# A change to a kernel

A Trainium2 kernel in Tile. Each change is traced through the code before it is run; then its result is given, and at the end why.

## The inputs

From the reference program:

~~~python
D_MODEL = 1024
BATCH = 1
SEQ = 1024
DEPTH = 2
N_MIXERS = 2
N_CONV_LAYERS = (DEPTH + 1) // 2
N_ATTN_LAYERS = DEPTH // 2
WIDTH = D_MODEL
N_PROJ = 4
CONV_K = 3
N_DIFF_HEADS = 8
HEAD_DIM = 64
V_DIM = 2 * HEAD_DIM
N_MAPS = 2 * N_DIFF_HEADS
NUM_BUCKETS = 32
MAX_EXACT = NUM_BUCKETS // 2
REL_MAX_DIST = 128
Q_BLOCK = 128
RMS_EPS = 1e-6
kernel_name = "hybrid_shortconv_diffattn_trunk"
_drawn_inputs = setup_inputs
def setup_inputs(seed: int = 0) -> dict:
    key = jax.random.key(seed)
    ks = jax.random.split(key, 13)
    f32 = jnp.float32
    x = jax.random.normal(ks[0], (BATCH, SEQ, D_MODEL), f32)
    norm_g = 1.0 + 0.02 * jax.random.normal(ks[1], (DEPTH, D_MODEL), f32)
    w_in = jax.random.normal(ks[2], (DEPTH, D_MODEL, N_PROJ * WIDTH), f32) * D_MODEL ** -0.5
    w_out = jax.random.normal(ks[3], (DEPTH, WIDTH, D_MODEL), f32) * WIDTH ** -0.5
    conv_w = jax.random.normal(ks[4], (N_CONV_LAYERS, WIDTH, CONV_K), f32) * CONV_K ** -0.5
    lambda_q1 = 0.1 * jax.random.normal(ks[5], (N_ATTN_LAYERS, HEAD_DIM), f32)
    lambda_k1 = 0.1 * jax.random.normal(ks[6], (N_ATTN_LAYERS, HEAD_DIM), f32)
    lambda_q2 = 0.1 * jax.random.normal(ks[7], (N_ATTN_LAYERS, HEAD_DIM), f32)
    lambda_k2 = 0.1 * jax.random.normal(ks[8], (N_ATTN_LAYERS, HEAD_DIM), f32)
    subln_g = 1.0 + 0.02 * jax.random.normal(ks[9], (N_ATTN_LAYERS, V_DIM), f32)
    rel_bias = 0.5 * jax.random.normal(ks[10], (NUM_BUCKETS, N_MAPS), f32)
    final_g = 1.0 + 0.02 * jax.random.normal(ks[11], (D_MODEL,), f32)
    return {"x": x, "norm_g": norm_g, "w_in": w_in, "w_out": w_out, "conv_w": conv_w,
            "lambda_q1": lambda_q1, "lambda_k1": lambda_k1, "lambda_q2": lambda_q2,
            "lambda_k2": lambda_k2, "subln_g": subln_g, "rel_bias": rel_bias,
            "final_g": final_g}
def setup_inputs(seed=0):
    import zlib
    import numpy as np
    out = dict(_drawn_inputs(seed))
    spreads = {}
    factors = {'lambda_q1': 64.0,
     'lambda_q2': 3.051,
     'lambda_k2': 4.731,
     'subln_g': 21.768,
     'final_g': 8.003}
    for name, (base, spread) in spreads.items():
        noise = np.random.default_rng([zlib.crc32(name.encode()), seed]).standard_normal(out[name].shape)
        drawn = base * np.exp(spread * noise) if base else spread * noise
        out[name] = __import__('jax').numpy.asarray(drawn.astype(out[name].dtype))
    for name, factor in factors.items():
        out[name] = (out[name] * factor).astype(out[name].dtype)
    return out
~~~

## The kernel

This version passes the check below.

~~~python
import math
from contextlib import ExitStack
import numpy as np
import concourse.bass as bass
import concourse.tile as tile
from concourse import mybir
from concourse._compat import with_exitstack
from concourse.masks import make_identity
F32 = mybir.dt.float32
F32R = mybir.dt.float32r
F16 = mybir.dt.float16
BF16 = mybir.dt.bfloat16
I32 = mybir.dt.int32
AF = mybir.ActivationFunctionType
ALU = mybir.AluOpType
AX = mybir.AxisListType.X
PSUM = bass.MemoryType.PSUM
DRAM = bass.MemoryType.DRAM
P = 128
D = 1024
S = 1024
KC = D // P
NH = 8
HD = 64
NMAPS = 16
NBUCK = 32
EPS = 1e-6
LAM_INIT = 0.8 - 0.6 * math.exp(-0.3)
MASK = -3.0e38
STRIP = 384
class Ring:
    def __init__(self, pool, tags):
        self.pool, self.tags, self.n = pool, tags, 0
    def tile(self, shape, dtype, name):
        tag = self.tags[self.n % len(self.tags)]
        self.n += 1
        return self.pool.tile(shape, dtype, tag=tag, name=name)
@with_exitstack
def trunk(ctx: ExitStack, tc: tile.TileContext, a: dict, out: bass.AP):
    nc = tc.nc
    V, A, G, T = nc.vector, nc.scalar, nc.gpsimd, nc.tensor
    dma = nc.sync.dma_start
    def f(t):
        return t.bitcast(F32)
    const = ctx.enter_context(tc.tile_pool(name="const", bufs=1))
    xp = ctx.enter_context(tc.tile_pool(name="xp", bufs=KC))
    wp = ctx.enter_context(tc.tile_pool(name="wp", bufs=1))
    sl = ctx.enter_context(tc.tile_pool(name="sl", bufs=1))
    sm = ctx.enter_context(tc.tile_pool(name="sm", bufs=1))
    dram = ctx.enter_context(tc.tile_pool(name="dram", bufs=1, space=DRAM))
    psm = ctx.enter_context(tc.tile_pool(name="psm", bufs=3, space=PSUM))
    pss = ctx.enter_context(tc.tile_pool(name="pss", bufs=2, space=PSUM))
    psa = ctx.enter_context(tc.tile_pool(name="psa", bufs=1, space=PSUM))
    WARM = 10
    def ring(name, n):
        return Ring(sl, [f"{name}{i}" for i in range(n)])
    r_k, r_q, r_v, r_z = ring("k", 4), ring("q", 5), ring("v", 4), ring("z", 2)
    r_p1, r_p2, r_w = ring("pa", 5), ring("pb", 3), ring("w", 1)
    y_tags = r_k.tags + r_q.tags + r_v.tags + r_p2.tags
    free = r_z.tags + r_p1.tags + r_w.tags
    g_sb = const.tile([P, 2, KC], F32, name="g_sb")
    dma(out=g_sb, in_=a["norm_g"])
    ident = const.tile([P, P], F32, name="ident")
    ones_r = const.tile([P, P], F32R, name="ones_r")
    ones = f(ones_r)
    ones16 = const.tile([P, 1], BF16, name="ones16")
    neghalf = const.tile([P, KC], F32, name="neghalf")
    cw = const.tile([P, KC, 3], F32, name="cw")
    fg = const.tile([P, KC], F32, name="fg")
    gsub = const.tile([P, 1], F32, name="gsub")
    rcol = const.tile([P, KC], F32, name="rcol")
    r_bc = const.tile([P, S], F32, name="r_bc")
    def constants():
        make_identity(nc, ident)
        V.memset(neghalf, 1.0)
        V.tensor_copy(out=ones_r, in_=neghalf[:, 0:1].to_broadcast([P, P]))
        V.memset(ones16, 1.0)
        V.memset(neghalf, -0.5)
        dma(out=cw, in_=a["conv_w"])
        V.tensor_scalar(out=cw, in0=cw, scalar1=0.5, scalar2=None, op0=ALU.mult)
        dma(out=fg, in_=a["final_g"])
        dma(out=gsub, in_=a["subln_g"])
        V.tensor_scalar(out=gsub, in0=gsub, scalar1=0.5 * (1.0 - LAM_INIT), scalar2=None, op0=ALU.mult)
    zero = sl.tile([P, 512], F16, tag=free[0], name="zero")
    V.memset(zero, 0.0)
    warm = psa.tile([P, 512], F32, tag="av", name="warm")
    for i in range(WARM):
        T.matmul(warm, lhsT=zero[:, :P], rhs=zero, start=True, stop=True)
    def unit(src, dst=None, raw=None, gain=None):
        wr = wp.tile([P, D], F32, tag="wr", bufs=1, name="wr") if raw is None else raw
        dma(out=wr, in_=src)
        wh, wl = dst or [wp.tile([P, D], F32R, tag=t, bufs=2, name=t) for t in ("wh", "wl")]
        with tc.high_priority():
            if gain is None:
                A.activation(out=wh, in_=wr, func=AF.Copy)
                G.tensor_tensor(out=wl, in0=wr, in1=f(wh), op=ALU.subtract)
            else:
                A.activation(out=wh, in_=wr, func=AF.Copy, scale=gain)
                V.scalar_tensor_tensor(out=wl, in0=wr, scalar=gain, in1=f(wh), op0=ALU.mult, op1=ALU.subtract)
        return wh, wl
    def mm3(ps, wh, wl, rh, rl, ranges, ks=range(KC)):
        for k in ks:
            s = slice(k * P, (k + 1) * P)
            for w, r in ((wh, rh), (wh, rl), (wl, rh)):
                for o, t, n in ranges:
                    T.matmul(ps[:, o:o + n], lhsT=w[:, s], rhs=r[k][:, t:t + n],
                             start=(k == 0 and r is rh and w is wh), stop=(k == KC - 1 and w is wl))
    HALF = (slice(0, 512), slice(512, 1024))
    FULL = ((0, 0, 512), (512, 512, 512))
    def new_x():
        xh = [xp.tile([P, S], F32R, tag="xh", name=f"xh{k}") for k in range(KC)]
        xl = [xp.tile([P, S], F32R, tag="xl", name=f"xl{k}") for k in range(KC)]
        return xh, xl
    def bf16_parts(sq, r1, r2, engs):
        def upper(t):
            return t.bitcast(BF16).rearrange("p (n two) -> p n two", two=2)[:, :, 1]
        engs[0].tensor_tensor(out=r1, in0=sq, in1=upper(sq), op=ALU.subtract)
        engs[1].tensor_tensor(out=r2, in0=r1, in1=upper(r1), op=ALU.subtract)
        return upper(sq), upper(r1), r2
    def col_sums(parts, n):
        cps = psa.tile([P, 512], F32, tag="av", name="cps")
        one = ones[:, 0:1] if parts[0].dtype == F32 else ones16
        for b in range(n):
            for i, part in enumerate(parts):
                T.matmul(cps[:, b:b + 1], lhsT=part[:, b * P:(b + 1) * P], rhs=one,
                         start=(i == 0), stop=(i == len(parts) - 1))
        return cps[:, :n]
    def norm_cols(sqs, n, rdst, tmp=None):
        if tmp:
            for sq in sqs[1:]:
                V.tensor_tensor(out=sqs[0], in0=sqs[0], in1=sq, op=ALU.add)
            sqs = bf16_parts(sqs[0], *tmp, (V, V))
        cps = col_sums(sqs, n)
        ms = const.tile([P, KC], F32, tag="ms", bufs=1, name="ms")
        V.tensor_scalar(out=ms[:, :n], in0=cps, scalar1=1.0 / D, scalar2=EPS, op0=ALU.mult, op1=ALU.add)
        G.tensor_tensor(out=rdst, in0=ms[:, :n], in1=neghalf[:, :n], op=ALU.pow)
    def spread(r, tiles, eng):
        n = r.shape[-1]
        rh = const.tile([P, 2, 4], F32R, tag="rh", bufs=2, name="rh")
        rh, rl = rh[:, 0, :n], rh[:, 1, :n]
        eng.tensor_copy(out=rh, in_=r)
        eng.tensor_tensor(out=rl, in0=r, in1=f(rh), op=ALU.subtract)
        for src, dg in zip((rh, rl), tiles):
            eng.tensor_tensor(out=dg, in0=ident.unsqueeze(1).to_broadcast([P, n, P]),
                              in1=f(src).unsqueeze(2).to_broadcast([P, n, P]), op=ALU.mult)
    def rows(tiles, n, at=None):
        pool, tag = at or (psa, "av")
        bps = pool.tile([P, 512], F32, tag=tag, name="bps")
        for i, dg in enumerate(tiles):
            T.matmul(bps[:, :n * P], lhsT=ones_r, rhs=dg.rearrange("p a b -> p (a b)"), start=(i == 0), stop=(i == 1))
        return bps[:, :n * P]
    def norm_rows(rsrc, dst, n, tags):
        for b0 in range(0, n, 4):
            nb = min(4, n - b0)
            dgs = sl.tile([P, 2, nb, P], F32R, tag=tags[b0 // 4 % len(tags)], name="dg")
            dgs = dgs[:, 0], dgs[:, 1]
            spread(rsrc[:, b0:b0 + nb], dgs, V)
            bps = rows(dgs, nb, (psm, "mm") if b0 else None)
            if dst is not None:
                A.activation(out=dst[:, b0 * P:(b0 + nb) * P], in_=bps, func=AF.Copy)
        return bps
    x2d = dram.tile([KC, P, S], F32, name="x2d")
    rrd = dram.tile([NH, 2, 512], F32, name="rrd")
    yd = dram.tile([NH, 2, P, 512], F32, name="yd")
    stripd = dram.tile([NMAPS, STRIP], F32, name="stripd")
    t_r2, t_acc, t_sq, t_v, t_xr, t_t = free[0], free[1], free[2], free[3], free[4:6], free[6:8]
    r_xr, r_t = Ring(sl, t_xr), Ring(sl, t_t)
    xh, xl = new_x()
    w3 = [(sl.tile([P, D], F32R, tag=y_tags[7 + 3 * u], name="w3h"),
           sl.tile([P, D], F32R, tag=y_tags[8 + 3 * u], name="w3l"),
           sl.tile([P, D], F32, tag=y_tags[9 + 3 * u], name="w3r")) for u in range(3)]
    ps3 = [[(pss.tile([P, 1024], F32, tag="sc", name="big"), FULL)],
           [(pss.tile([P, 1024], F32, tag="sc", name="big"), FULL)],
           [(psm.tile([P, 512], F32, tag="mm", name="mm"), ((0, 0, 512),)),
            (psm.tile([P, 512], F32, tag="mm", name="mm"), ((0, 512, 512),))]]
    acc = sl.tile([P, S], F32, tag=t_acc, name="acc")
    xrs = {}
    def pieces(k):
        return HALF if k == 0 else (slice(0, S),)
    def load_x(k):
        xrs[k] = r_xr.tile([P, S], F32, name="xr")
        for s in pieces(k):
            dma(out=xrs[k][:, s], in_=a["xT"][k][:, s])
    def split_x(k):
        xr = xrs.pop(k)
        for s in pieces(k):
            V.tensor_scalar(out=xh[k][:, s], in0=xr[:, s], scalar1=g_sb[:, 0, k:k + 1], scalar2=None, op0=ALU.mult)
            V.scalar_tensor_tensor(out=xl[k][:, s], in0=xr[:, s], scalar=g_sb[:, 0, k:k + 1], in1=f(xh[k])[:, s],
                                   op0=ALU.mult, op1=ALU.subtract)
        if k == 0:
            A.activation(out=acc, in_=xr, func=AF.Square)
            return
        sq = sl.tile([P, S], F32, tag=t_sq, name="sq")
        A.activation(out=sq, in_=xr, func=AF.Square)
        G.tensor_tensor(out=acc, in0=acc, in1=sq, op=ALU.add)
    for k2 in range(0, KC, 2):
        s2 = slice(k2 * P, (k2 + 2) * P)
        for u, (wh, wl, wr) in enumerate(w3):
            dma(out=wr[:, s2], in_=a["w_in0"][u][:, s2])
            if u == 0:
                load_x(k2)
        load_x(k2 + 1)
        for u, (wh, wl, wr) in enumerate(w3):
            A.activation(out=wh[:, s2], in_=wr[:, s2], func=AF.Copy)
            G.tensor_tensor(out=wl[:, s2], in0=wr[:, s2], in1=f(wh)[:, s2], op=ALU.subtract)
        for k in (k2, k2 + 1):
            split_x(k)
            for (wh, wl, _), pts in zip(w3, ps3):
                for pt, rng in pts:
                    mm3(pt, wh, wl, xh, xl, rng, ks=(k,))
        if k2 == 0:
            constants()
    with tc.high_priority(offset=100):
        norm_cols([acc], KC, rcol, (r_xr.tile([P, S], F32, name="r1"), r_xr.tile([P, S], BF16, name="r2")))
        norm_rows(rcol, r_bc, KC, [t_acc, t_xr[0]])
    r2 = sl.tile([P, S], F32, tag=t_r2, name="r2")
    V.tensor_tensor(out=r2, in0=r_bc, in1=r_bc, op=ALU.mult)
    yh = [sl.tile([P, S], F32R, tag=y_tags[2 * k], name=f"yh{k}") for k in range(KC)]
    yl = [sl.tile([P, S], F32R, tag=y_tags[2 * k + 1], name=f"yl{k}") for k in range(KC)]
    for c in range(KC):
        ps = {}
        for gi, gname in enumerate("cuzb"):
            if c == 0 and gi < 3:
                ps[gname] = [pt[:, o:o + 512] for pt, rng in ps3[gi] for o, _, _ in rng]
            else:
                wh, wl = unit(a["w_in0"][4 * c + gi])
                pt = pss.tile([P, 1024], F32, tag="sc", name="big")
                mm3(pt, wh, wl, xh, xl, FULL)
                ps[gname] = [pt[:, s] for s in HALF]
            if gname == "c":
                crs = []
                for i, s in enumerate(HALF):
                    cr = sm.tile([P, 512], F32, tag="hi", bufs=2, name="cr")
                    if c == 0:
                        A.activation(out=cr, in_=ps["c"][i], func=AF.Copy)
                    else:
                        V.tensor_tensor(out=cr, in0=ps["c"][i], in1=r2[:, s], op=ALU.mult)
                    crs.append(cr)
            elif gname == "u":
                v = sl.tile([P, S], F32, tag=t_v, name="v")
                for i, s in enumerate(HALF):
                    V.tensor_tensor(out=v[:, s], in0=ps["u"][i], in1=crs[i], op=ALU.mult)
                if c == 0:
                    V.tensor_tensor(out=v, in0=v, in1=r2, op=ALU.mult)
                t = r_t.tile([P, S], F32, name="t")
                G.tensor_scalar(out=t, in0=v, scalar1=cw[:, c, 2:3], scalar2=0.0, op0=ALU.mult, op1=ALU.add)
                for j in (1, 2):
                    V.scalar_tensor_tensor(out=t[:, j:], in0=v[:, :S - j], scalar=cw[:, c, 2 - j:3 - j],
                                           in1=t[:, j:], op0=ALU.mult, op1=ALU.add)
            elif gname == "z":
                zs = []
                for i, s in enumerate(HALF):
                    zr = sm.tile([P, 512], F32, tag="lo", bufs=2, name="zr")
                    V.tensor_tensor(out=zr, in0=ps["z"][i], in1=r_bc[:, s], op=ALU.mult)
                    th = sm.tile([P, 512], F32, tag=("dgh", "dgl")[i], name="th")
                    A.activation(out=th, in_=zr, func=AF.Tanh, scale=0.5)
                    V.scalar_tensor_tensor(out=th, in0=th, scalar=1.0, in1=zr, op0=ALU.add, op1=ALU.mult)
                    G.tensor_tensor(out=th, in0=th, in1=r_bc[:, s], op=ALU.mult)
                    zs.append(th)
                for i, s in enumerate(HALF):
                    G.tensor_tensor(out=t[:, s], in0=t[:, s], in1=zs[i], op=ALU.mult)
            else:
                for i, s in enumerate(HALF):
                    V.tensor_tensor(out=t[:, s], in0=ps["b"][i], in1=t[:, s], op=ALU.mult)
                A.activation(out=yh[c], in_=t, func=AF.Copy)
                V.tensor_tensor(out=yl[c], in0=t, in1=f(yh[c]), op=ALU.subtract)
    rb = sl.tile([NBUCK, NMAPS], F32, tag=t_r2, name="rb")
    dma(out=rb, in_=a["rel_bias"])
    oh = sl.tile([NBUCK, 256], F32, tag=t_sq, name="oh")
    dma(out=oh, in_=a["onehot"])
    bias_ps = psa.tile([P, 512], F32, tag="av", name="bias_ps")
    T.matmul(bias_ps[:NMAPS, :256], lhsT=rb, rhs=oh, start=True, stop=True)
    strip = sl.tile([NMAPS, STRIP], F32, tag=t_v, name="strip")
    V.memset(strip[:, :P - 1], MASK)
    V.tensor_copy(out=strip[:, P - 1:P + 255], in_=bias_ps[:NMAPS, :256])
    V.memset(strip[:, P + 255:], 0.0)
    dma(out=stripd, in_=strip)
    lq = sl.tile([P, 4, HD], F32, tag=t_r2, name="lq")
    dma(out=lq, in_=a["lam"].unsqueeze(0).partition_broadcast(P))
    lp = sl.tile([P, 2, HD], F32, tag=t_v, name="lp")
    V.tensor_tensor(out=lp, in0=lq[:, 0:4:2, :], in1=lq[:, 1:4:2, :], op=ALU.mult)
    ls = const.tile([P, 2], F32, name="ls")
    V.reduce_sum(out=ls, in_=lp, axis=AX)
    le = const.tile([P, 2], F32, name="le")
    A.activation(out=le, in_=ls, func=AF.Exp)
    lam = const.tile([P, 1], F32, name="lam")
    V.tensor_tensor(out=lam, in0=le[:, 0:1], in1=le[:, 1:2], op=ALU.subtract)
    V.tensor_scalar(out=lam, in0=lam, scalar1=LAM_INIT, scalar2=None, op0=ALU.add)
    lab = const.tile([P, 1], F32, name="lab")
    V.scalar_tensor_tensor(out=lab, in0=lam, scalar=-1.0, in1=lam, op0=ALU.mult, op1=ALU.max)
    V.tensor_scalar(out=lab, in0=lab, scalar1=1.0, scalar2=None, op0=ALU.add)
    V.reciprocal(out=lab, in_=lab)
    cc = const.tile([P, 1], F32, name="cc")
    V.tensor_scalar(out=cc, in0=lab, scalar1=2.0 ** 14, scalar2=None, op0=ALU.mult)
    nlam = const.tile([P, 1], F32, name="nlam")
    V.tensor_scalar(out=nlam, in0=lam, scalar1=-1.0, scalar2=None, op0=ALU.mult)
    ec2 = const.tile([P, 1], F32, name="ec2")
    V.tensor_scalar(out=ec2, in0=cc, scalar1=cc, scalar2=EPS, op0=ALU.mult, op1=ALU.mult)
    V.tensor_scalar(out=ec2, in0=ec2, scalar1=1e-37, scalar2=None, op0=ALU.max)
    xh, xl = new_x()
    acc = sl.tile([P, S], F32, tag=t_acc, name="acc")
    for d in range(KC):
        wh, wl = unit(a["w_out0"][d])
        xr = r_xr.tile([P, S], F32, name="xr")
        dma(out=xr, in_=a["xT"][d])
        pt = pss.tile([P, 1024], F32, tag="sc", name="big")
        mm3(pt, wh, wl, yh, yl, FULL)
        x2 = r_t.tile([P, S], F32, name="x2")
        V.tensor_tensor(out=x2, in0=pt, in1=xr, op=ALU.add)
        A.activation(out=xh[d], in_=x2, func=AF.Copy, scale=g_sb[:, 1, d:d + 1])
        V.scalar_tensor_tensor(out=xl[d], in0=x2, scalar=g_sb[:, 1, d:d + 1], in1=f(xh[d]),
                               op0=ALU.mult, op1=ALU.subtract)
        dma(out=x2d[d], in_=x2)
        if d == 0:
            A.activation(out=acc, in_=x2, func=AF.Square)
        else:
            sq = sl.tile([P, S], F32, tag=t_sq, name="sq")
            A.activation(out=sq, in_=x2, func=AF.Square)
            if d < KC - 1:
                G.tensor_tensor(out=acc, in0=acc, in1=sq, op=ALU.add)
    def input_norm():
        norm_cols([acc, sq], KC, rcol, (r_xr.tile([P, S], F32, name="r1"), r_xr.tile([P, S], BF16, name="r2")))
        norm_rows(rcol, r_bc, KC, [t_acc, t_xr[0]])
    heads = [dict() for _ in range(NH)]
    def proj(src, halves=(0, 1)):
        wh, wl = unit(src)
        for half in halves:
            s = HALF[half]
            pt = psm.tile([P, 512], F32, tag="mm", name="mm")
            mm3(pt, wh, wl, xh, xl, ((0, s.start, 512),))
            yield half, s, pt
    def proj_z(h, keep=None):
        for half, s, pt in proj(a["w_in1"][2 * NH + h]):
            with tc.high_priority():
                zr = sm.tile([P, 512], F32, tag="tq", name="zr")
                V.tensor_tensor(out=zr, in0=pt, in1=r_bc[:, s], op=ALU.mult)
            th = sm.tile([P, 512], F32, tag="hi", bufs=2, name="th") if keep is None else keep[:, s]
            A.activation(out=th, in_=zr, func=AF.Tanh, scale=0.5)
            V.scalar_tensor_tensor(out=th, in0=th, scalar=1.0, in1=zr, op0=ALU.add, op1=ALU.mult)
            if keep is None:
                o = heads[h]["o"]
                G.tensor_tensor(out=o[:, s], in0=o[:, s], in1=th, op=ALU.mult)
                dma(out=yd[h, half], in_=o[:, s])
    def proj_qk(h, kind, norm=None):
        own = (slice(0, HD), slice(HD, P))
        heads[h][kind] = tiles = {}
        if kind == "k":
            for m in range(2):
                tiles[m] = r_k.tile([P, S], F32R, name="kt")
        for half, s, pt in proj(a["w_in1"][(NH if kind == "k" else 0) + h], dict.fromkeys(g // 2 for g in order(h))):
            if norm and half == 0:
                norm()
            if kind == "q":
                for m in range(2):
                    tiles[m, half] = r_q.tile([P, 2, 512], F32R, name="qt")
            with tc.high_priority():
                tq = sm.tile([P, 512], F32, tag="tq", name="tq")
                if kind == "k":
                    V.scalar_tensor_tensor(out=tq, in0=pt, scalar=HD ** -0.5, in1=r_bc[:, s],
                                           op0=ALU.mult, op1=ALU.mult)
                    lo = sm.tile([P, 512], F32R, tag="lo", bufs=2, name="lo")
                    for m in range(2):
                        A.activation(out=tiles[m][own[m], s], in_=tq[own[m]], func=AF.Copy)
                        (G, V)[m].tensor_tensor(out=lo[own[m]], in0=tq[own[m]], in1=f(tiles[m])[own[m], s], op=ALU.subtract)
                        dma(out=f(tiles[m])[own[1 - m], s], in_=f(lo)[own[m]])
                else:
                    V.tensor_tensor(out=tq, in0=pt, in1=r_bc[:, s], op=ALU.mult)
                    for m in range(2):
                        qt = tiles[m, half]
                        A.activation(out=qt[own[m], 0, :], in_=tq[own[m]], func=AF.Copy)
                        G.tensor_tensor(out=qt[own[m], 1, :], in0=tq[own[m]], in1=f(qt)[own[m], 0, :], op=ALU.subtract)
                        dma(out=f(qt)[own[1 - m], ::-1, :], in_=f(qt)[own[m]])
    def proj_v(j, halves=range(4)):
        ws = [unit(a["w_v"][j, i]) for i in range(2)]
        if 0 in halves:
            vh, vl = (r_v.tile([P, KC, 256], F16, name="vt") for part in range(2))
            aux = r_w.tile([P, 4, 256], F32, name="aux")
            sq = sm.tile([P, 256], F32R, tag="sqw", name="sq")
            for k in range(KC):
                A.activation(out=aux[:, k % 4, :], in_=f(ws[k // 4][0])[:, (k % 4) * 256:(k % 4 + 1) * 256],
                             func=AF.Square, scale=g_sb[:, 1, k:k + 1])
                if k:
                    V.tensor_tensor(out=sq if k == KC - 1 else aux[:, k % 4, :], in0=aux[:, (k - 1) % 4, :],
                                    in1=aux[:, k % 4, :], op=ALU.add)
            nps = psa.tile([P, 512], F32, tag="av", name="nps")
            T.matmul(nps[:, :256], lhsT=ones_r, rhs=sq, start=True, stop=True)
            srow = aux[:, 0, :]
            half = aux[:, 1, :].bitcast(I32)
            V.tensor_scalar(out=half, in0=nps[:, :256].bitcast(I32), scalar1=24, scalar2=None, op0=ALU.logical_shift_right)
            V.tensor_scalar(out=half, in0=half, scalar1=-1, scalar2=199, op0=ALU.mult, op1=ALU.add)
            V.tensor_scalar(out=srow.bitcast(I32), in0=half, scalar1=23, scalar2=None, op0=ALU.logical_shift_left)
            sd = aux[:, 2, :].rearrange("p (a b) -> p a b", b=P)
            G.tensor_tensor(out=sd, in0=srow.rearrange("p (a b) -> p a b", b=P),
                            in1=ident.unsqueeze(1).to_broadcast([P, 2, P]), op=ALU.mult)
            us = sm.tile([P, 2], F32, tag="us", bufs=2, name="us")
            V.reduce_sum(out=us, in_=sd, axis=AX)
            V.reciprocal(out=us, in_=us)
            for h in (2 * j, 2 * j + 1):
                heads[h]["v"] = vh, vl, us[:, h % 2:h % 2 + 1], srow
        vh, vl, _, srow = heads[2 * j]["v"]
        for tp in halves:
            pt = psm.tile([P, 2, 256], F32, tag="mm", name="mm")
            for i in range(2):
                ts = slice((2 * tp + i) * P, (2 * tp + i + 1) * P)
                for k in range(KC):
                    wh, wl = ws[k // 4]
                    kk = slice((k % 4) * 256, (k % 4 + 1) * 256)
                    T.matmul(pt[:, i, :], lhsT=xh[k][:, ts], rhs=wh[:, kk], start=(k == 0), stop=False)
                    T.matmul(pt[:, i, :], lhsT=xh[k][:, ts], rhs=wl[:, kk], start=False, stop=False)
                    T.matmul(pt[:, i, :], lhsT=xl[k][:, ts], rhs=wh[:, kk], start=False, stop=(k == KC - 1))
            bs = slice(2 * tp, 2 * tp + 2)
            with tc.high_priority():
                tv = sm.tile([P, 2, 256], F32, tag="tq", name="tv")
                for i in range(2):
                    V.scalar_tensor_tensor(out=tv[:, i, :], in0=pt[:, i, :], scalar=rcol[:, 2 * tp + i:2 * tp + i + 1],
                                           in1=srow, op0=ALU.mult, op1=ALU.mult)
                A.activation(out=vh[:, bs, :], in_=tv, func=AF.Copy)
                G.tensor_tensor(out=vl[:, bs, :], in0=tv, in1=vh[:, bs, :], op=ALU.subtract)
    def scores(h, g, qi):
        hd = heads[h]
        qb = 2 * g + qi
        L = (qb + 1) * P
        n = max(256, L)
        st = sm.tile([P, 2], F32, tag="st", bufs=4, name="st")
        p1_ = r_p1.tile([P, S], F32, name="p1")
        p2_ = r_p2.tile([P, S], F32, name="p2")
        near = slice(max(0, L - 256), L)
        nw = min(256, L)
        off = 128 if qb == 4 else 0
        for maps in ((0, 1),) if n <= 512 else ((0,), (1,)):
            sc = pss.tile([P, len(maps), 1024 // len(maps)], F32, tag="sc", name="sc")[:, :, off:]
            for i, m in enumerate(maps):
                qt = hd["q"][m, g // 2]
                kt = hd["k"][m]
                ts = slice((qb % 4) * P, (qb % 4 + 1) * P)
                cuts = sorted({0, min(n, 512 - off), n})
                for c0, c1_ in zip(cuts, cuts[1:]):
                    for var in range(2):
                        T.matmul(sc[:, i, c0:c1_], lhsT=qt[:, var, ts], rhs=kt[:, c0:c1_],
                                 start=(var == 0), stop=(var == 1))
            ms = slice(maps[0], maps[-1] + 1)
            V.tensor_tensor(out=sc[:, :, near], in0=sc[:, :, near], in1=hd["bias"][:, ms, nw - 1::-1], op=ALU.add)
            nm = sm.tile([P, 2], F32, tag="nm", bufs=4, name="nm")
            V.tensor_reduce(out=nm[:, ms], in_=sc[:, :, :L], axis=AX, op=ALU.max, negate=True)
            for i, m in enumerate(maps):
                A.activation(out=(p1_, p2_)[m][:, :L], in_=sc[:, i, :L], func=AF.Exp, bias=nm[:, m:m + 1],
                             accum_out=st[:, m:m + 1])
        cs = sm.tile([P, 2], F32, tag="cs", bufs=2, name="cs")
        V.reciprocal(out=cs, in_=st)
        V.tensor_scalar(out=cs[:, 1:2], in0=cs[:, 1:2], scalar1=st[:, 0:1], scalar2=nlam, op0=ALU.mult, op1=ALU.mult)
        V.tensor_scalar(out=cs[:, 0:1], in0=cs[:, 0:1], scalar1=cc, scalar2=None, op0=ALU.mult)
        V.scalar_tensor_tensor(out=p1_[:, :L], in0=p2_[:, :L], scalar=cs[:, 1:2], in1=p1_[:, :L],
                               op0=ALU.mult, op1=ALU.add)
        p16 = p2_.bitcast(F16)
        ah, al = p16[:, :L], p16[:, L:2 * L]
        if qb >= 5:
            A.activation(out=p1_[:, :L], in_=p1_[:, :L], func=AF.Copy, scale=cs[:, 0:1])
            A.activation(out=ah, in_=p1_[:, :L], func=AF.Copy)
            G.tensor_tensor(out=al, in0=p1_[:, :L], in1=ah, op=ALU.subtract)
        else:
            A.activation(out=ah, in_=p1_[:, :L], func=AF.Copy, scale=cs[:, 0:1])
            V.scalar_tensor_tensor(out=al, in0=p1_[:, :L], scalar=cs[:, 0:1], in1=ah, op0=ALU.mult, op1=ALU.subtract)
        at = p1_.bitcast(F16).rearrange("p (b q) -> p b q", q=P)
        dma(out=at[:, :2 * qb + 2, :], in_=p16[:, :2 * L], transpose=True)
        hd["at", qb] = at
    def values(h, g):
        hd = heads[h]
        es = slice((h % 2) * P, (h % 2 + 1) * P)
        vh, vl, us, _ = hd["v"]
        av = psa.tile([P, 512], F32, tag="av", name="av")
        for qi in range(2):
            qb = 2 * g + qi
            at = hd["at", qb]
            for kb in range(qb + 1):
                for v, r in ((vh, kb), (vh, qb + 1 + kb), (vl, kb)):
                    T.matmul(av[:, qi * P:(qi + 1) * P], lhsT=v[:, kb, es], rhs=at[:, r, :],
                             start=(kb == 0 and r == 0 and v is vh), stop=(kb == qb and v is vl))
        if "o" not in hd:
            hd["o"] = r_z.tile([P, S], F32, name="o")
        with tc.high_priority():
            V.tensor_scalar(out=hd["o"][:, g * 256:(g + 1) * 256], in0=av[:, :256], scalar1=us, scalar2=None, op0=ALU.mult)
    def head_norm(h, half):
        o = heads[h]["o"][:, HALF[half]]
        sq = sm.tile([P, 512], F32, tag="dgh", name="sqo")
        A.activation(out=sq, in_=o, func=AF.Square)
        parts = bf16_parts(sq, sm.tile([P, 512], F32, tag="dgl", name="r1"),
                           sm.tile([P, 512], BF16, tag="r2", name="r2"), (G, G))
        cps = col_sums(parts, 4)
        rr = sm.tile([P, 4], F32, tag="rr", bufs=2, name="rr")
        V.tensor_scalar(out=rr, in0=cps, scalar1=1.0 / P, scalar2=ec2, op0=ALU.mult, op1=ALU.add)
        G.tensor_tensor(out=rr, in0=rr, in1=neghalf[:, 0:4], op=ALU.pow)
        with nc.allow_non_contiguous_dma(reason="512 single elements"):
            dma(out=rrd[h, half].rearrange("(b p) -> p b", p=P), in_=rr)
        rb = sm.tile([P, 512], F32, tag="dgh", name="rb")
        dma(out=rb, in_=rrd[h, half].unsqueeze(0).partition_broadcast(P))
        yield
        G.tensor_tensor(out=o, in0=o, in1=rb, op=ALU.mult)
        yield
    norms = []
    def attention(h):
        heads[h]["bias"] = bias = sm.tile([P, 2, 256], F32, tag="bias", bufs=2, name="bias")
        src = stripd[2 * h:2 * h + 1, :]
        dma(out=bias, in_=bass.AP(src.tensor, src.offset, [[1, P], [STRIP, 2], [1, 256]]))
        for i, g in enumerate(order(h)):
            for qi in range(2):
                scores(h, g, qi)
            values(h, g)
            if i % 2 == 0 and norms:
                next(norms.pop())
            if i % 2:
                norms.append(head_norm(h, g // 2))
                next(norms[-1])
    AHEAD = 4000
    def order(h):
        return (3, 2, 1, 0) if h in DESC else (0, 1, 2, 3)
    DESC = (1, 3)
    proj_qk(0, "k", input_norm)
    proj_qk(0, "q")
    proj_v(0)
    for h in range(NH):
        with tc.high_priority(offset=AHEAD):
            attention(h)
        if h + 1 < NH:
            proj_qk(h + 1, "k")
            proj_qk(h + 1, "q")
        if h > 0:
            proj_z(h - 1)
        if h + 2 - h % 2 < NH:
            proj_v(h // 2 + 1, (2 * (h % 2), 2 * (h % 2) + 1))
    L7 = NH - 1
    next(norms.pop())
    sz7 = r_k.tile([P, S], F32, name="sz7")
    proj_z(L7, sz7)
    o7 = heads[L7]["o"]
    yh, yl = new_x()
    r_yr = Ring(sl, [r_k.tags[1], r_q.tags[r_q.n % 5]])
    def split_y(h, half, yr):
        s = HALF[half]
        A.activation(out=yh[h][:, s], in_=yr, func=AF.Copy)
        (G, V)[h % 2].tensor_tensor(out=yl[h][:, s], in0=yr, in1=f(yh[h])[:, s], op=ALU.subtract)
    def fetch_y(half, r_yr):
        s = HALF[half]
        for h in range(L7):
            if h % 2 == 0:
                yr2 = r_yr.tile([P, 2, 512], F32, name="yr")
            dma(out=yr2[:, h % 2, :], in_=yd[h, half])
            split_y(h, half, yr2[:, h % 2, :])
        V.tensor_tensor(out=o7[:, s], in0=o7[:, s], in1=sz7[:, s], op=ALU.mult)
        split_y(L7, half, o7[:, s])
    def out_part(t0, n, x3s):
        ts = slice(t0, t0 + n)
        acc = sm.tile([P, n], F32, tag="tq", name="acc") if n == 512 else sm.tile([P, n], F32, tag="bias", bufs=2, name="acc")
        for d in range(KC):
            wh, wl = out_unit(d)
            xr = sm.tile([P, n], F32, tag="hi", bufs=2, name="xr")
            dma(out=xr, in_=x2d[d][:, ts])
            pt = psm.tile([P, 512], F32, tag="mm", name="mm")
            mm3(pt, wh, wl, yh, yl, ((0, t0, n),))
            x3 = x3s[d // 2][:, d % 2, :]
            with tc.high_priority():
                V.tensor_tensor(out=x3, in0=pt[:, :n], in1=xr, op=ALU.add)
            if d == 0:
                A.activation(out=acc, in_=x3, func=AF.Square)
            else:
                sq = sm.tile([P, n], F32, tag="dgh", name="sq")
                A.activation(out=sq, in_=x3, func=AF.Square)
                if d < KC - 1:
                    G.tensor_tensor(out=acc, in0=acc, in1=sq, op=ALU.add)
            A.activation(out=x3, in_=x3, func=AF.Copy, scale=fg[:, d:d + 1])
        return acc, sq
    def finish(t0, n, x3s, accs):
        nb = n // P
        rc = const.tile([P, 4], F32, tag="rc", bufs=2, name="rc")
        tmp = None if t0 + n == S else (sm.tile([P, n], F32, tag="dgl", name="r1"), sm.tile([P, n], BF16, tag="r2", name="r2"))
        norm_cols(accs, nb, rc[:, :nb], tmp)
        rt = None if t0 + n == S else r_bc[:, t0:t0 + n]
        rps = norm_rows(rc, rt, nb, r_p1.tags[:1])
        for d in range(0, KC, 2):
            pair = x3s[d // 2]
            eng, r = (V, rps[:, :n]) if rt is None else (G, rt)
            eng.tensor_tensor(out=pair, in0=pair, in1=r.unsqueeze(1).to_broadcast([P, 2, n]), op=ALU.mult)
            dma(out=out[d:d + 2, :, t0:t0 + n].rearrange("d p t -> p d t"), in_=pair)
    def x3_tiles(tags, n):
        tiles = [sl.tile([P, 1024 // n, n], F32, tag=tag, name="x3") for tag in tags]
        return [t[:, i:i + 2, :] for t in tiles for i in range(0, 1024 // n, 2)]
    fetch_y(0, r_yr)
    q7 = [r_q.tags[(r_q.n + 1 + i) % 5] for i in range(4)]
    wtags = [None] * 4 + r_v.tags[:2] + q7 + r_k.tags[2:] + r_w.tags + r_p2.tags
    wo = []
    def out_unit(d):
        if d == len(wo):
            dst = None if d < 2 else [sl.tile([P, D], F32R, tag=t, name="wo") for t in wtags[2 * d:2 * d + 2]]
            raw = r_yr.tile([P, D], F32, name="wr") if d % 2 else None
            wo.append(unit(a["w_out1"][d], dst, raw, gsub))
        return wo[d]
    x3a = x3_tiles(r_v.tags[2:] + r_z.tags[:1] + r_p1.tags[1:2], 512)
    accs = out_part(0, 512, x3a)
    fetch_y(1, r_yr)
    finish(0, 512, x3a, accs)
    for t0, tags in ((512, r_p1.tags[2:4]), (768, [r_p1.tags[4]] + r_z.tags[1:])):
        x3b = x3_tiles(tags, 256)
        finish(t0, 256, x3b, out_part(t0, 256, x3b))
def _onehot():
    d = np.arange(256)
    large = 16 + (np.log(np.maximum(d, 1).astype(np.float32) / np.float32(16))
                  / np.float32(math.log(8.0)) * np.float32(16)).astype(np.int32)
    b = np.where(d < 16, d, np.minimum(large, NBUCK - 1))
    m = np.zeros((NBUCK, 256), np.float32)
    m[b, np.arange(256)] += 1.0
    m[NBUCK - 1] -= 1.0
    return m
def _layout(i):
    c = np.ascontiguousarray
    w_in, w_out = np.asarray(i["w_in"]), np.asarray(i["w_out"])
    w0 = w_in[0].reshape(KC, P, 4, KC, P)[:, :, [1, 2, 3, 0]]
    w1 = w_in[1].reshape(KC, P, 4, KC, P)
    ar = {
        "xT": c(np.asarray(i["x"])[0].T).reshape(KC, P, S),
        "w_in0": c(w0.transpose(3, 2, 1, 0, 4)).reshape(32, P, D),
        "w_in1": c(w1[:, :, [0, 1, 3]].transpose(2, 3, 1, 0, 4)).reshape(24, P, D),
        "w_v": c(w_in[1][:, 2 * D:3 * D].reshape(2, 4, P, 4, 256).transpose(3, 0, 2, 1, 4)).reshape(4, 2, P, D),
        "w_out0": c(w_out[0].reshape(KC, P, KC, P).transpose(2, 1, 0, 3)).reshape(KC, P, D),
        "w_out1": c(w_out[1].reshape(KC, P, KC, P).transpose(2, 1, 0, 3)).reshape(KC, P, D),
        "norm_g": c(np.asarray(i["norm_g"]).reshape(2, KC, P).transpose(2, 0, 1)),
        "final_g": c(np.asarray(i["final_g"]).reshape(KC, P).T),
        "conv_w": c(np.asarray(i["conv_w"])[0].reshape(KC, P, 3).transpose(1, 0, 2)),
        "subln_g": c(np.asarray(i["subln_g"])[0].reshape(P, 1)),
        "rel_bias": c(np.asarray(i["rel_bias"])),
        "lam": c(np.stack([np.asarray(i[n])[0] for n in ("lambda_q1", "lambda_k1", "lambda_q2", "lambda_k2")])),
        "onehot": _onehot(),
    }
    return ar
def kernel(**inputs):
    import concourse.bacc as bacc
    from concourse.bass_utils import run_bass_kernel_spmd as run
    nc = bacc.Bacc("TRN2", target_bir_lowering=False, num_devices=1)
    arrays, aps = {}, {}
    for name, arr in _layout(inputs).items():
        arrays[f"in_{name}"] = arr
        aps[name] = nc.dram_tensor(f"in_{name}", arr.shape, mybir.dt.from_np(arr.dtype), kind="ExternalInput").ap()
    out = nc.dram_tensor("out_T", (KC, P, S), F32, kind="ExternalOutput").ap()
    with tile.TileContext(nc, schedule_with_timeline_sim=True) as tc:
        trunk(tc, aps, out)
    r = run(nc, [arrays], core_ids=[0])
    got = np.asarray(r.results[0]["out_T"]).reshape(D, S)
    return np.ascontiguousarray(got.T).reshape(1, S, D)
~~~

## The check

Each version is built for the chip and then run in the instruction-level simulator with its race detector on. The run must end, and the outputs must be finite and agree with the reference within bounds. A version can fail by a data race, a semaphore race, a deadlock, NaN or inf, wrong values, a read of memory that it has not written, or a refusal by the build. The simulator fills memory that was never written with NaN and refuses most reads of bytes that still belong to an earlier tile. Tile gives a tile its slot at its first write; tiles of one tag take their slots in the order in which the code first writes them, while other ready work may be reordered; a deadlock over slots is found when the kernel is built. The race detector takes semaphore waits and drains, with what follows from them, as order. Queue order serves between TensorE's matmuls and transposes, except in the row-tile case below; on another engine it does not order a compute instruction's write after an earlier compute instruction's read, whatever the distance. It also counts as data races, when nothing orders them, two engines on one PSUM bank and 32-partition quadrant, reads included; two matmuls from different row tiles of one tiling mode into one bank and quadrant; and two Pool instructions in which different Q7 cores both read or both write the same 16 partitions, the cores being counted from each operand's start partition. A wait on an engine's compute instruction covers its earlier compute instructions. Most reads of SBUF or PSUM bytes last written under another tensor's name are refused, padding included.

## Change 1, to the kernel above

~~~diff
--- before.py
+++ after.py
@@ -341,15 +341,16 @@
                 o = heads[h]["o"]
                 G.tensor_tensor(out=o[:, s], in0=o[:, s], in1=th, op=ALU.mult)
                 dma(out=yd[h, half], in_=o[:, s])
-    def proj_qk(h, kind, norm=None):
+            yield
+    def proj_qk(h, kind, norm=False):
         own = (slice(0, HD), slice(HD, P))
         heads[h][kind] = tiles = {}
         if kind == "k":
             for m in range(2):
                 tiles[m] = r_k.tile([P, S], F32R, name="kt")
-        for half, s, pt in proj(a["w_in1"][(NH if kind == "k" else 0) + h], dict.fromkeys(g // 2 for g in order(h))):
+        for half, s, pt in proj(a["w_in1"][(NH if kind == "k" else 0) + h], (0, 1)):
             if norm and half == 0:
-                norm()
+                yield
             if kind == "q":
                 for m in range(2):
                     tiles[m, half] = r_q.tile([P, 2, 512], F32R, name="qt")
@@ -370,6 +371,7 @@
                         A.activation(out=qt[own[m], 0, :], in_=tq[own[m]], func=AF.Copy)
                         G.tensor_tensor(out=qt[own[m], 1, :], in0=tq[own[m]], in1=f(qt)[own[m], 0, :], op=ALU.subtract)
                         dma(out=f(qt)[own[1 - m], ::-1, :], in_=f(qt)[own[m]])
+            yield
     def proj_v(j, halves=range(4)):
         ws = [unit(a["w_v"][j, i]) for i in range(2)]
         if 0 in halves:
@@ -398,16 +400,23 @@
             for h in (2 * j, 2 * j + 1):
                 heads[h]["v"] = vh, vl, us[:, h % 2:h % 2 + 1], srow
         vh, vl, _, srow = heads[2 * j]["v"]
+        pts = {tp: psm.tile([P, 2, 256], F32, tag="mm", name="mm") for tp in halves}
+        for u, (wh, wl) in enumerate(ws):
+            for tp in halves:
+                for i in range(2):
+                    ts = slice((2 * tp + i) * P, (2 * tp + i + 1) * P)
+                    for k in range(4 * u, 4 * u + 4):
+                        kk = slice((k % 4) * 256, (k % 4 + 1) * 256)
+                        T.matmul(pts[tp][:, i, :], lhsT=xh[k][:, ts], rhs=wh[:, kk], start=(k == 0 and i == 0), stop=False,
+                                 skip_group_check=True)
+                        T.matmul(pts[tp][:, i, :], lhsT=xh[k][:, ts], rhs=wl[:, kk], start=False, stop=False,
+                                 skip_group_check=True)
+                        T.matmul(pts[tp][:, i, :], lhsT=xl[k][:, ts], rhs=wh[:, kk], start=False, stop=(k == KC - 1),
+                                 skip_group_check=True)
+            if u == 0:
+                yield
         for tp in halves:
-            pt = psm.tile([P, 2, 256], F32, tag="mm", name="mm")
-            for i in range(2):
-                ts = slice((2 * tp + i) * P, (2 * tp + i + 1) * P)
-                for k in range(KC):
-                    wh, wl = ws[k // 4]
-                    kk = slice((k % 4) * 256, (k % 4 + 1) * 256)
-                    T.matmul(pt[:, i, :], lhsT=xh[k][:, ts], rhs=wh[:, kk], start=(k == 0), stop=False)
-                    T.matmul(pt[:, i, :], lhsT=xh[k][:, ts], rhs=wl[:, kk], start=False, stop=False)
-                    T.matmul(pt[:, i, :], lhsT=xl[k][:, ts], rhs=wh[:, kk], start=False, stop=(k == KC - 1))
+            pt = pts[tp]
             bs = slice(2 * tp, 2 * tp + 2)
             with tc.high_priority():
                 tv = sm.tile([P, 2, 256], F32, tag="tq", name="tv")
@@ -416,6 +425,7 @@
                                            in1=srow, op0=ALU.mult, op1=ALU.mult)
                 A.activation(out=vh[:, bs, :], in_=tv, func=AF.Copy)
                 G.tensor_tensor(out=vl[:, bs, :], in0=tv, in1=vh[:, bs, :], op=ALU.subtract)
+        yield
     def scores(h, g, qi):
         hd = heads[h]
         qb = 2 * g + qi
@@ -485,6 +495,7 @@
         A.activation(out=sq, in_=o, func=AF.Square)
         parts = bf16_parts(sq, sm.tile([P, 512], F32, tag="dgl", name="r1"),
                            sm.tile([P, 512], BF16, tag="r2", name="r2"), (G, G))
+        yield
         cps = col_sums(parts, 4)
         rr = sm.tile([P, 4], F32, tag="rr", bufs=2, name="rr")
         V.tensor_scalar(out=rr, in0=cps, scalar1=1.0 / P, scalar2=ec2, op0=ALU.mult, op1=ALU.add)
@@ -493,47 +504,42 @@
             dma(out=rrd[h, half].rearrange("(b p) -> p b", p=P), in_=rr)
         rb = sm.tile([P, 512], F32, tag="dgh", name="rb")
         dma(out=rb, in_=rrd[h, half].unsqueeze(0).partition_broadcast(P))
-        yield
         G.tensor_tensor(out=o, in0=o, in1=rb, op=ALU.mult)
         yield
-    norms = []
-    def attention(h):
+    def bias_of(h):
         heads[h]["bias"] = bias = sm.tile([P, 2, 256], F32, tag="bias", bufs=2, name="bias")
         src = stripd[2 * h:2 * h + 1, :]
         dma(out=bias, in_=bass.AP(src.tensor, src.offset, [[1, P], [STRIP, 2], [1, 256]]))
-        for i, g in enumerate(order(h)):
-            for qi in range(2):
-                scores(h, g, qi)
-            values(h, g)
-            if i % 2 == 0 and norms:
-                next(norms.pop())
-            if i % 2:
-                norms.append(head_norm(h, g // 2))
-                next(norms[-1])
-    AHEAD = 4000
-    def order(h):
-        return (3, 2, 1, 0) if h in DESC else (0, 1, 2, 3)
-    DESC = (1, 3)
-    proj_qk(0, "k", input_norm)
-    proj_qk(0, "q")
-    proj_v(0)
-    for h in range(NH):
-        with tc.high_priority(offset=AHEAD):
-            attention(h)
-        if h + 1 < NH:
-            proj_qk(h + 1, "k")
-            proj_qk(h + 1, "q")
-        if h > 0:
-            proj_z(h - 1)
-        if h + 2 - h % 2 < NH:
-            proj_v(h // 2 + 1, (2 * (h % 2), 2 * (h % 2) + 1))
     L7 = NH - 1
-    next(norms.pop())
-    sz7 = r_k.tile([P, S], F32, name="sz7")
-    proj_z(L7, sz7)
-    o7 = heads[L7]["o"]
-    yh, yl = new_x()
-    r_yr = Ring(sl, [r_k.tags[1], r_q.tags[r_q.n % 5]])
+    blocks = [(h, qb) for h in range(L7 - 1) for qb in range(8)]
+    blocks += [(h, 4 * half + i) for half in range(2) for h in (L7 - 1, L7) for i in range(4)]
+    LAG = 3
+    kq = {(h, kind): proj_qk(h, kind, norm=h == 0) for h in range(NH) for kind in "kq"}
+    zg = {h: proj_z(h) for h in range(L7)}
+    def gate7():
+        sz7.append(r_k.tile([P, S], F32, name="sz7"))
+        yield from proj_z(L7, sz7[0])
+    sz7 = []
+    zg[L7] = gate7()
+    def k(h):
+        next(kq[h, "k"])
+    def q(h):
+        next(kq[h, "q"])
+    def z(h):
+        next(zg[h])
+    vs = {}
+    def v(j, part):
+        if (j, part) not in vs:
+            vs[j, part] = proj_v(j, (2 * part, 2 * part + 1))
+        next(vs[j, part])
+    fill = {i: [] for i in range(8 * NH)}
+    for h in range(L7):
+        items = [(v, h // 2 + 1, h % 2)] * 2 * (h < L7 - 1) + [(k, h + 1)] * 2 + [(z, h - 1)] * 2 * (h > 0) + [(q, h + 1)] * 2
+        if h == L7 - 1:
+            items = [(k, L7), (k, L7), (q, L7), (q, L7), (z, h - 1), (z, h - 1), None, None, (z, h), (z, h), None, (z, L7), (z, L7)]
+        for i, item in enumerate(items, 8 * h):
+            fill[i].append(item)
+    yh, yl, wo = [], [], []
     def split_y(h, half, yr):
         s = HALF[half]
         A.activation(out=yh[h][:, s], in_=yr, func=AF.Copy)
@@ -545,13 +551,14 @@
                 yr2 = r_yr.tile([P, 2, 512], F32, name="yr")
             dma(out=yr2[:, h % 2, :], in_=yd[h, half])
             split_y(h, half, yr2[:, h % 2, :])
-        V.tensor_tensor(out=o7[:, s], in0=o7[:, s], in1=sz7[:, s], op=ALU.mult)
+        o7 = heads[L7]["o"]
+        V.tensor_tensor(out=o7[:, s], in0=o7[:, s], in1=sz7[0][:, s], op=ALU.mult)
         split_y(L7, half, o7[:, s])
-    def out_part(t0, n, x3s):
+    def out_part(t0, n, x3s, wtags=None, r_yr=None):
         ts = slice(t0, t0 + n)
         acc = sm.tile([P, n], F32, tag="tq", name="acc") if n == 512 else sm.tile([P, n], F32, tag="bias", bufs=2, name="acc")
         for d in range(KC):
-            wh, wl = out_unit(d)
+            wh, wl = out_unit(d, wtags, r_yr)
             xr = sm.tile([P, n], F32, tag="hi", bufs=2, name="xr")
             dma(out=xr, in_=x2d[d][:, ts])
             pt = psm.tile([P, 512], F32, tag="mm", name="mm")
@@ -559,6 +566,7 @@
             x3 = x3s[d // 2][:, d % 2, :]
             with tc.high_priority():
                 V.tensor_tensor(out=x3, in0=pt[:, :n], in1=xr, op=ALU.add)
+            sq = None
             if d == 0:
                 A.activation(out=acc, in_=x3, func=AF.Square)
             else:
@@ -567,7 +575,7 @@
                 if d < KC - 1:
                     G.tensor_tensor(out=acc, in0=acc, in1=sq, op=ALU.add)
             A.activation(out=x3, in_=x3, func=AF.Copy, scale=fg[:, d:d + 1])
-        return acc, sq
+            yield acc, sq
     def finish(t0, n, x3s, accs):
         nb = n // P
         rc = const.tile([P, 4], F32, tag="rc", bufs=2, name="rc")
@@ -583,23 +591,66 @@
     def x3_tiles(tags, n):
         tiles = [sl.tile([P, 1024 // n, n], F32, tag=tag, name="x3") for tag in tags]
         return [t[:, i:i + 2, :] for t in tiles for i in range(0, 1024 // n, 2)]
-    fetch_y(0, r_yr)
-    q7 = [r_q.tags[(r_q.n + 1 + i) % 5] for i in range(4)]
-    wtags = [None] * 4 + r_v.tags[:2] + q7 + r_k.tags[2:] + r_w.tags + r_p2.tags
-    wo = []
-    def out_unit(d):
+    def out_unit(d, wtags, r_yr):
         if d == len(wo):
             dst = None if d < 2 else [sl.tile([P, D], F32R, tag=t, name="wo") for t in wtags[2 * d:2 * d + 2]]
             raw = r_yr.tile([P, D], F32, name="wr") if d % 2 else None
             wo.append(unit(a["w_out1"][d], dst, raw, gsub))
         return wo[d]
-    x3a = x3_tiles(r_v.tags[2:] + r_z.tags[:1] + r_p1.tags[1:2], 512)
-    accs = out_part(0, 512, x3a)
-    fetch_y(1, r_yr)
-    finish(0, 512, x3a, accs)
-    for t0, tags in ((512, r_p1.tags[2:4]), (768, [r_p1.tags[4]] + r_z.tags[1:])):
-        x3b = x3_tiles(tags, 256)
-        finish(t0, 256, x3b, out_part(t0, 256, x3b))
+    def layer1():
+        ahead = kq[0, "k"], kq[0, "q"]
+        for it in ahead:
+            next(it)
+        input_norm()
+        for it in ahead:
+            next(it)
+        for it in ahead:
+            next(it)
+        for part in (0, 0, 1, 1):
+            v(0, part)
+        norms = []
+        for i, (h, qb) in enumerate(blocks):
+            if "bias" not in heads[h]:
+                bias_of(h)
+            scores(h, qb // 2, qb % 2)
+            for it in norms:
+                next(it)
+            norms = []
+            for item in fill[i]:
+                if item:
+                    item[0](*item[1:])
+            if i >= LAG and (i - LAG) % 2:
+                ph, pqb = blocks[i - LAG]
+                values(ph, pqb // 2)
+                if pqb % 4 == 3:
+                    norms.append(head_norm(ph, pqb // 4))
+                    next(norms[-1])
+        r_yr = Ring(sl, [r_k.tags[1], r_q.tags[r_q.n % 5]])
+        q7 = [r_q.tags[(r_q.n + 1 + i) % 5] for i in range(4)]
+        wtags = [None] * 4 + r_v.tags[:2] + q7 + r_k.tags[2:] + r_z.tags[:1] + r_p2.tags
+        yh[:], yl[:] = new_x()
+        fetch_y(0, r_yr)
+        x3a = x3_tiles(r_p1.tags[4:] + r_w.tags + r_v.tags[2:], 512)
+        for d, accs in enumerate(out_part(0, 512, x3a, wtags, r_yr)):
+            for it in norms:
+                next(it)
+            norms = []
+            if d in (0, 3):
+                values(L7, 2 + d // 3)
+            if d == 3:
+                norms.append(head_norm(L7, 1))
+                next(norms[0])
+        fetch_y(1, r_yr)
+        done = [(0, 512, x3a, accs)]
+        for t0, tags in ((512, r_p1.tags[2:4]), (768, r_p1.tags[1:2] + r_z.tags[1:])):
+            x3b = x3_tiles(tags, 256)
+            for d, accs in enumerate(out_part(t0, 256, x3b)):
+                if d == 2:
+                    finish(*done.pop())
+            done.append((t0, 256, x3b, accs))
+        finish(*done.pop())
+    with tc.manual_schedule(engines={mybir.EngineType.PE}):
+        layer1()
 def _onehot():
     d = np.arange(256)
     large = 16 + (np.log(np.maximum(d, 1).astype(np.float32) / np.float32(16))
~~~

### Trace

1. The hunks in order.
 - `proj_z` and `proj_qk` become generators with a `yield` per half. `proj_qk` always walks halves (0, 1). Tags touched include `mm`, `tq`, k0-k3, q0-q4.
 - `proj_v`: two `mm` tiles are held over a `yield`, with one start per bank.
 - `head_norm`: a `yield` moves ahead of `col_sums` (tags `dgh`, `dgl`, `r2`, `av`).
 - `attention` is replaced by `blocks`, `LAG = 3` and `fill`.
 - `out_part` becomes a generator with new `x3` and `wtags` tags.
 - `layer1` runs under `tc.manual_schedule(engines={mybir.EngineType.PE})`, and the high-priority wrap of attention is gone.

2. First trips. For head 0, k and q each stop at the norm `yield` with one `mm` tile held. `input_norm` then takes `av` for its first `rows` and a third `mm` for b0 = 4. That makes 3 of 3 slots, and the third is freed by the copy into `r_bc`. The second `next` evacuates half 0 and the third runs half 1. This closes.

3. `proj_v` accumulation. `start=(k == 0 and i == 0)` clears the whole bank's bits, as the Trainium skill's PSUM page says. The i = 1 columns therefore find clear bits and overwrite on their first matmul, then add. All 128 rows are written, so no quadrant is partial. Between the two calls only `sc` and `av` tiles are written by TensorE, so holding two of three `mm` slots is harmless. This closes.

4. p1 ring of 5. At an odd block b, `values` runs at i = b + 3 after `scores(i)`, so blocks i-4 to i are live. Five tiles fit five tags.

5. `head_norm` in the loop. `values` for (h, 7) runs at i = 8h+10, and `for it in norms: next(it)` completes the norm at 8h+11. For heads below 6, `z(h)` comes at 8(h+1)+4 and +5, which is 8h+12 and 8h+13. This closes for heads 0 to 5.

6. Query ring, 5 tags at 4 tiles per head. Head h takes n = 4h to 4h+3 in the order (0,0), (1,0), (0,1), (1,1) of (map, half).
 - h = 0: the fill has v, v, k, k, q, q, so q(1) runs at i = 4 and 5. Tile n = 7 takes q2, which still holds head 0's (0,1) until `scores(0, 3, 1)` at i = 7.
 - Could that stop TensorE? The second half's `tq` is held until then, as that tag has one buffer. Between i = 5 and i = 7 TensorE issues only scores and `values`, and neither needs `tq`. The next `tq` user comes at i = 8. This closes.
 - Middle heads 1 to 5: q(h+1) runs at 8h+6 and 8h+7. At 8h+7, after the scores of qb 7, head h's tiles are finished with. This closes.

7. The last pair breaks that pattern. Blocks 48-51 are (6, 0..3), 52-55 are (7, 0..3), 56-59 are (6, 4..7) and 60-63 are (7, 4..7).
 - Head 6: n = 24, 25, 26, 27 take q4, q0, q1, q2. Tile (0,1) is in q1 and is read by `scores` at blocks 56-59 through `hd["q"][m, g // 2]`.
 - Head 7: n = 28, 29, 30, 31 take q3, q4, q0, q1. q(7) is filled at i = 50 and 51. Tile (1,1), n = 31, is first written at i = 51 into q1.
 - That write must wait for the release of n = 26, after the TensorE scores of block 59. Is anything TensorE needs before block 59 held behind it?

8. Following the held tiles:
 - `tq = sm.tile([P, 512], F32, tag="tq", name="tq")` for q(7) half 1 is read by `A.activation(out=qt[own[m], 0, :], in_=tq[own[m]]...` for m = 1, which writes n = 31. So `tq` stays held until block 59.
 - i = 52, z(5) half 0: `zr = sm.tile([P, 512], F32, tag="tq", name="zr")` gets no slot, so the read of its `mm` tile waits. One `mm` slot is held.
 - i = 53, z(5) half 1: the second `mm` slot is held in the same way.
 - i = 56, z(6) half 0: the third `mm` slot is held.
 - i = 57, z(6) half 1: a fourth `mm` tile is wanted and `psm` has `bufs=3`. Its matmuls cannot start. With TensorE kept in code order, scores 58 and 59 stand behind them.

9. A second path to the same stop. Head 7's `o` takes z1, as r_z has 2 tags, after head 5's `o`. Head 5's `o` is released only after z(5)'s `G.tensor_tensor(out=o[:, s], ...)` and its store, both waiting on `zr`.
 - `values(7, 0)` at i = 56, for block 53, fills `av`, but its evacuation into `o` waits for z1. `av` has one buffer.
 - `values(7, 1)` at i = 58, for block 55, needs `av` on TensorE before block 59's scores. It cannot get it.
 - The cycle is: block 59 scores → q1 → `tq` → z(5) → z1 → `av` → TensorE ahead of block 59.

10. Could other engines reorder out of it? ScalarE, VectorE and Pool may run other ready work, but each link above is a missing slot. Tiles of one tag are first written in code order, so z(5)'s `zr` cannot pass q(7)'s `tq`. Only TensorE running block 59 early would free q1, and `manual_schedule` names PE, the engine on which these matmuls are ordered by code. The printed lines do not show that call's body. Its name and argument indicate code order on TensorE.

11. A separate fault in the same items. z(6) is called at i = 56 and 57, and its second call reads `o[:, 512:]` of head 6. `values(6, 2)` and `values(6, 3)` run only at i = 60 and 62. That half is read before any write under that tile, over head 4's bytes in z0, and its store to `yd[6, 1]` takes the wrong data. This would be refused in simulation, if the build got that far.

12. Tail, briefly.
 - `x3a` takes pa4 (block 59's, consumed at i = 62), w0, v2 and v3. v2 is first written at d = 4, after `values(L7, 3)` at d = 3.
 - `dgh`: sqo of head 7, then `sq` of d = 4, then `rb`. The `sq` write waits for `col_sums`, which TensorE reaches after d = 4's matmuls, and those need no `dgh`. No cycle here.
 - `sz7` takes k0 at i = 59, after block 59's scores are issued. This closes.

13. Ranking. The slot cycle of steps 7 to 9 does not depend on timing when TensorE follows code order, and it is met when the kernel is built. The early read in step 11 is certain too, but it is met only by a run. The forecast is a deadlock over slots, with the read of another tile's bytes as the fallback if TensorE order is looser than its call suggests.

Verdict before the run: it deadlocks (chance of passing: 3 in 100).

### Result

The version deadlocked.

~~~text
DeadlockException: Deadlock detected!
Tile yr_8652 (needed by I-8653, InstDMACopy from kernel.py::552) is waiting for a slot of tag 'k1' of pool 'sl' (bufs=1); all of that tag's slots are held by kt_7036.
Tile yr_8659 (needed by I-8660, InstDMACopy from kernel.py::552) is waiting for a slot of tag 'q2' of pool 'sl' (bufs=1); all of that tag's slots are held by qt_7522.
Tile qt_7868 (needed by I-7874, InstActivation from kernel.py::371) is waiting for a slot of tag 'q1' of pool 'sl' (bufs=1); all of that tag's slots are held by qt_7521.
Tile zr_7931 (needed by I-7932, InstTensorTensor from kernel.py::336) is waiting for a slot of tag 'tq' of pool 'sm' (bufs=1); all of that tag's slots are held by tq_7869.
Tile wr_8796 (needed by I-8797, InstDMACopy from kernel.py::91) is waiting for a slot of tag 'wr' (without tag= or offset=, a tile's tag is its name) of pool 'wp' (bufs=1); all of that tag's slots are held by wr_8685.
Tile wh_8687 (needed by I-8689, InstActivation from kernel.py::98) is waiting for a slot of tag 'wh' (without tag= or offset=, a tile's tag is its name) of pool 'wp' (bufs=2); all of that tag's slots are held by wh_8125, wh_8347.
Tile o_8171 (needed by I-8172, InstTensorScalarPtr from kernel.py::491) is waiting for a slot of tag 'z1' of pool 'sl' (bufs=1); all of that tag's slots are held by o_7282.
Tile mm_8203 (needed by I-8204, InstMatmult from kernel.py::106) is waiting for a slot of tag 'mm' (without tag= or offset=, a tile's tag is its name) of pool 'psm' (bufs=3); all of that tag's slots are held by mm_7906, mm_7971, mm_8129.
If the tiles on a line above must be live at the same time, raise bufs= for their tag or give some of them another tag.
  line 693, in kernel: with tile.TileContext(nc, schedule_with_timeline_sim=True) as tc:
~~~

## Trying a fix

Steps 7 to 9 found it: qt_7868 waits for q1 under qt_7521, so tq_7869 blocks zr_7931; o_8171 and mm_8203 follow. The second q(7) half must come after block 59's scores. Step 11's early z(6) half must follow its norm, at 63.

~~~diff
--- before.py
+++ after.py
@@ -537,5 +537,5 @@
         items = [(v, h // 2 + 1, h % 2)] * 2 * (h < L7 - 1) + [(k, h + 1)] * 2 + [(z, h - 1)] * 2 * (h > 0) + [(q, h + 1)] * 2
         if h == L7 - 1:
-            items = [(k, L7), (k, L7), (q, L7), (q, L7), (z, h - 1), (z, h - 1), None, None, (z, h), (z, h), None, (z, L7), (z, L7)]
+            items = [(k, L7), (k, L7), (q, L7), None, (z, h - 1), (z, h - 1)] + [None] * 5 + [(q, L7), (z, L7), (z, L7), (z, h), (z, h)]
         for i, item in enumerate(items, 8 * h):
             fill[i].append(item)
~~~

At i = 59 block 59's scores already stand ahead on TensorE, so q1 comes free and block 60 still finds its queries. z(6) runs at 62 and 63, where the second half is normed. The q(7) weights stay in one of two `wh` and `wl` slots from 50 to 59; z(5) fits the other. The tail and the race check, which the deadlock hid, are the remaining risk. Chance of passing: 72 in 100.

The patched version passed the check.

The run confirms that the build ends and the outputs agree; the patched version was not run on a chip. The patch cures both the slot cycle and step 11's early gate, but no run tested either move alone. The interleaved `blocks`, `LAG` and TensorE code order stay. Given up are the early second half of `q(7)`, now filled just before block 60, and the fill places of `z(6)` and `z(7)`.

## Why change 1 failed

The deciding rule is the check's text: a tile takes its slot at its first write, in code order within a tag. With TensorE also kept in code order, a ring slot's last reader there must not stand behind TensorE work that cannot start until that slot is free, whether it waits for the slot itself or through tiles held meanwhile. Before the change, `proj_qk(h + 1, "q")` stood after all of `attention(h)`, so the scores freeing a slot came first in code. Step 11's rule: a gate's multiplication into `o` must follow `values` and the norm of its half.

On a chip. The build stops while the instructions are being ordered, so no program exists and nothing reaches a chip.

The trace in hindsight. Steps 7 to 9 decided it, and the message confirms the links `q1`, `tq`, `mm` and `z1`. It does not list step 9's `av`: `values(7, 1)` at i = 58 stands in TensorE's code order behind the stopped matmul of i = 57.

Step 6 is false at "The next `tq` user comes at i = 8". At i = 8 `v(1, 1)` stops at its `yield` before `tv`; the first `tq` use is at i = 9. Its conclusion stands.

Step 10 rested on the unseen body of `tc.manual_schedule`; the result fits code order on TensorE.

Step 11's early read is right by the code but was not run: the deadlock stopped the build first. The patched version lacks it: `z(6)` runs at i = 62 and 63, its second half after `values(6, 3)` at i = 62 and the norm's end at i = 63.

To carry over. When a change interleaves work whose tiles share a rotating ring, recompute each tile's tag and last reader. Then check which staging tiles stay held, and what the in-order engine needs before that reader.
